# A change to a kernel

A Trainium2 kernel in raw Bass. Each change is traced through the code before it is run; then its result is given, and at the end why.

## The inputs

From the reference program:

~~~python
D_MODEL = 1024
BATCH = 1
SEQ = 512
DEPTH = 2
NORM_EPS = 1e-6
N_BUCKETS = 32
MAX_DISTANCE = 128
N_ATTN_HEADS = 8
SSM_HEADS = 8
SSM_HEAD_DIM = 64
SSM_D_INNER = SSM_HEADS * SSM_HEAD_DIM
SSM_GROUPS = 2
SSM_STATE = 128
SSM_CONV = 4
SSM_CHUNK = 128
SSM_CONV_CH = SSM_D_INNER + 2 * SSM_GROUPS * SSM_STATE
DSA_HEADS = N_ATTN_HEADS
DSA_HEAD_DIM = 64
IDX_HEADS = 4
IDX_DIM = 64
DSA_TOPK = 256
DSA_Q_BLOCK = 128
EVEN_SPLITS = (SSM_D_INNER, SSM_CONV_CH, SSM_HEADS, DSA_HEADS * DSA_HEAD_DIM, DSA_HEAD_DIM, DSA_HEAD_DIM, IDX_HEADS * IDX_DIM, IDX_DIM, IDX_HEADS)
EVEN_COLS = sum(EVEN_SPLITS)
EVEN_MIX = SSM_D_INNER + DSA_HEADS * DSA_HEAD_DIM
NSA_HEADS = N_ATTN_HEADS
NSA_KV_GROUPS = 2
NSA_HEAD_DIM = 128
NSA_KV_DIM = NSA_KV_GROUPS * NSA_HEAD_DIM
CMP_BLOCK = 32
CMP_STRIDE = 16
SEL_BLOCK = 64
SEL_TOPN = 16
WINDOW = 512
NSA_Q_BLOCK = 32
ODD_SPLITS = (NSA_HEADS * NSA_HEAD_DIM,) + (NSA_KV_DIM,) * 6 + (3 * NSA_HEADS,)
ODD_COLS = sum(ODD_SPLITS)
~~~

The reference program's inputs, by name, type and shape:

~~~text
x: float32 [1, 512, 1024]
rel_bias: float32 [32, 8]
attn_norm: float32 [2, 1024]
ffn_norm: float32 [2, 1024]
even_w_in: float32 [1, 1024, 2508]
even_conv_w: float32 [1, 4, 1024]
even_conv_b: float32 [1, 1024]
even_dt_bias: float32 [1, 8]
even_a_log: float32 [1, 8]
even_d_skip: float32 [1, 8]
even_ssm_norm: float32 [1, 512]
even_q_norm: float32 [1, 64]
even_k_norm: float32 [1, 64]
even_w_out: float32 [1, 1024, 1024]
odd_w_in: float32 [1, 1024, 2584]
odd_q_norm: float32 [1, 128]
odd_kc_norm: float32 [1, 128]
odd_ks_norm: float32 [1, 128]
odd_kw_norm: float32 [1, 128]
odd_cmp_pos_k: float32 [1, 32, 128]
odd_cmp_pos_v: float32 [1, 32, 128]
odd_cmp_k_w1: float32 [1, 4096, 128]
odd_cmp_k_w2: float32 [1, 128, 128]
odd_cmp_v_w1: float32 [1, 4096, 128]
odd_cmp_v_w2: float32 [1, 128, 128]
odd_w_out: float32 [1, 1024, 1024]
moe_router_group: float32 [2, 1024, 4]
moe_router_expert: float32 [2, 4, 1024, 8]
moe_w_gate: float32 [2, 32, 1024, 512]
moe_w_up: float32 [2, 32, 1024, 512]
moe_w_down: float32 [2, 32, 512, 1024]
~~~

## The kernel

This version passes the check below. Parts that the changes do not touch are left out, as marked.

~~~python
from contextlib import ExitStack, contextmanager
import numpy as np
import concourse.bass as bass
from concourse import mybir
F32 = mybir.dt.float32
BF16 = mybir.dt.bfloat16
I32 = mybir.dt.int32
ALU = mybir.AluOpType
ACT = mybir.ActivationFunctionType
AX = mybir.AxisListType
P = 128
SEQ, DM = 512, 1024
NT = SEQ // P
KD = DM // P
# ... lines 15 to 19 left out
BIAS_W = 2 * SEQ
TW = SEQ + P * (NT - 1)
SH, SD, SN, SG = 8, 64, 128, 2
DI = SH * SD
# ... lines 24 to 45 left out
C_OK = HEADS * OD
# ... lines 47 to 50 left out
NE = MG * EPG
FF = 512
NA = 2 * SEQ
CAP = 64
# ... lines 55 to 60 left out
EW = 2 * KD * FF + (FF // P) * DM
RING = 3
# ... lines 63 to 65 left out
O_X = RING * EW
O_HT = O_X + NT * DM
# ... lines 68 to 79 left out
def wait_apart(eng, *waits):
    waits = [(sem, value if isinstance(value, int) else eng.to_reg(value)) for sem, value in waits]
    if not isinstance(waits[0][1], int):
        eng.wait_ge(waits[0][0], 1)
    for sem, value in waits:
        eng.wait_ge(sem, value)
class Chain:
    def __init__(self, eng, sem):
        self.eng, self.sem, self.n, self.term = eng, sem, 0, None
# ... lines 89 to 95 left out
    def loose(self, ins):
# ... lines 97 to 103 left out
COUNTS_ON = {
# ... lines 105 to 108 left out
    "c_rows": ("abc_mm", 8), "cw1_in0": ("table_in", 32), "cw1_in1": ("ssm_gain_in", 16), "gl_exp": ("eac", 3),
    "hid_c": ("decay", 8), "kcT": ("z_silu", 4), "kc_ms": ("y_ms", 4), "kc_n": ("dA", 1), "kc_raw": ("a_exp", 1),
    "kc_rstd": ("y_rstd", 4), "kc_ss": ("acum", 1), "kc_turned": ("acum_mm", 1), "ok_n": ("mt", 8),
    "ok_out": ("tok_out", 6), "ok_turned": ("tok_turned", 6), "oq_n": ("qn", 4), "oq_out": ("qk_out", 5),
# ... lines 113 to 118 stand in the diff
    return COUNTS_ON[name][1] if name in COUNTS_ON else 0
class Env:
    def __init__(self, nc, ctx):
        self.nc, self.ctx, self.sems = nc, ctx, {}
    def sb(self, name, shape, dt=F32):
        return self.ctx.enter_context(self.nc.sbuf_tensor(name, shape, dt))
# ... lines 125 to 134 left out
def build(nc, ins, out):
    ctx = ExitStack()
    with ctx:
        ctx.enter_context(nc.allow_non_contiguous_dma(reason="small parameters, channels onto partitions"))
        env = Env(nc, ctx)
        sb, S = env.sb, env.s
        dram = lambda name, shape: nc.dram_tensor(name, shape, F32, kind="Internal").ap()
        arena = sb("arena", [P, ARENA])
        bank = [ctx.enter_context(nc.psum_tensor(f"bank{n}", [P, 512], F32)) for n in range(8)]
        def at(off, *dims):
            n = int(np.prod(dims))
            return split(arena[:, off:off + n], *dims) if len(dims) > 1 else arena[:, off:off + n]
        bias_row_d = dram("bias_row_d", [HEADS, BIAS_W])
        y_d = [dram(f"y_d{n}", [2 * NA, 512]) for n in range(2)]
        ident = sb("ident", [P, P])
# ... lines 150 to 181 left out
        xt = at(O_X, NT, DM)
# ... lines 183 to 212 left out
        def norm_diag(act, tag, i):
# ... lines 214 to 216 left out
            nc.scalar.activation(diag[:, i % 2], ident[:], ACT.Copy, scale=rstd[:, i:i + 1]).then_inc(S("diag"), 1)
# ... lines 218 to 231 left out
        def turn_evac(eng, tag, i, half, on_act=False):
# ... lines 233 to 245 left out
        TILES = tuple(range(NT))[::-1]
        score_bank = [bank[0], bank[1], bank[6], bank[7]]
        class Attention:
# ... lines 249 to 286 left out
            def done(self, eng):
                self.finished(eng, len(self.order) - 1)
# ... lines 289 to 348 left out
                    w, nk = min(P, u["L"]), len(self.tiles(u))
# ... lines 350 to 470 left out
        def outproj_act(act, tag, L):
            nt = f"m{L}n"
            def squares(half, i, n):
                act.wait_ge(S(f"{tag}_add"), past(f"{tag}_add") + n + 1)
                cs = slice(half * 512, (half + 1) * 512)
                nc.scalar.activation(rows[:, i, cs], xt[:, i, cs], ACT.Square, scale=DM ** -0.5,
                                     accum_out=(ss, ss1)[half][:, i:i + 1]).then_inc(S("mix_sq"), 1)
            def high_part(i):
                rows_ready(act, nt, i + 1)
                nc.scalar.activation(parts[0][i], rows[:, i, :], ACT.Copy).then_inc(S("m_hi"), 1)
# ... lines 481 to 492 left out
        def outproj_dve(dve, tag, L):
            nt = f"m{L}n"
            for half in range(2):
                for i in range(NT):
                    n = half * NT + i
                    dve.wait_ge(S(f"{tag}_mm"), past(f"{tag}_mm") + n + 1)
                    xs = xt[:, i if half else TILES[i], half * 512:(half + 1) * 512]
                    nc.vector.tensor_tensor(xs, xs, mix_bank(n)[:, :], ALU.add).then_inc(S(f"{tag}_add"), 1)
# ... lines 501 to 522 left out
        def middle_part(act, L, i):
            act.wait_ge(S("m_rest"), NT * L + i + 1)
            nc.scalar.activation(parts[1][i], rows[:, i, :], ACT.Copy).then_inc(S("m_mid"), 1)
# ... lines 526 to 543 left out
        O_QROWS = e0
# ... lines 545 to 572 left out
        brow = at(O_QROWS + BIAS_W, BIAS_W)
# ... lines 574 to 589 left out
        def load_chunk(sp, c, chunks, src, bufs, tag, done_jobs):
            nbuf = len(bufs)
            if c >= nbuf:
                sp.wait_ge(S(f"{tag}_mm"), past(f"{tag}_mm") + done_jobs[c - nbuf])
            off = 0
            for c0, n in chunks[c]:
                sp.dma_start(bufs[c % nbuf][:, :, off:off + n],
                             src[:, c0:c0 + n].rearrange("(k p) c -> p k c", p=P)).then_inc(S(f"{tag}_w{c}"), 16)
                off += n
        def even_sp(sp):
            for i in range(NT):
                sp.dma_start(xt[:, i, :], ins["x"][0, i * P:(i + 1) * P, :]).then_inc(S(f"x_in{i}"), 16)
# ... lines 602 to 605 left out
            sp.wait_ge(S("relb_ones"), 1)
# ... lines 607 to 619 left out
            sp.wait_ge(S("brow"), 2)
            sp.dma_start(bias_row_d, brow[0:HEADS, :]).then_inc(S("bias_out"), 16)
# ... lines 622 to 626 left out
            sp.dma_start(ssm_gain, bcast_rows(ins["even_ssm_norm"][0], DI)).then_inc(S("ssm_gain_in"), 16)
# ... lines 628 to 631 left out
        def load_bias(sp, done):
            src = bass.AP(bias_row_d.tensor, 0, [[1, P], [BIAS_W, HEADS], [1, TW]])
            sp.dma_start(T, src).then_inc(S(done), 16)
        def even_pe(pe):
# ... lines 636 to 674 left out
            def index_scores(i):
                if i == 1:
                    pe.wait_ge(S("ep_ev"), J_IK + 1)
                    pe.wait_ge(S("brow"), 2)
# ... lines 679 to 706 left out
            def queries(i):
# ... lines 708 to 710 left out
                else:
                    pe.wait_ge(*((S("tok_out"), 5) if i == 2 else (S("sq"), 3)))
# ... lines 713 to 744 left out
            for i in range(NT):
                if i < NT - 1:
                    queries(i + 1)
                if i >= 1:
                    pe.wait_ge(S("state"), i)
                    pe.wait_ge(S("sq"), 2)
# ... lines 751 to 754 left out
                if i < NT - 1:
# ... lines 756 to 760 left out
                    mm.then_inc(S("st_mm"), 1)
# ... lines 762 to 769 left out
                mm.then_inc(S("yd_mm"), 1)
# ... lines 771 to 791 left out
        def turn_queries(pe, i):
            pe.wait_ge(S("qn"), i + 1)
            if i == 0:
                pe.wait_ge(S("sq"), 4)
# ... lines 796 to 806 left out
        def even_act(act):
            for n in range(2):
                act.dma_start(acol[:, n, :], ins["attn_norm"][n].rearrange("(k p) -> p k", p=P)).then_inc(S("acol_in"), 16)
# ... lines 810 to 816 left out
            for half in range(2):
                act.wait_ge(S("bias_mm"), half + 1)
                nc.scalar.activation(brow[0:HEADS, half * 512:(half + 1) * 512], bank[4 + half][0:HEADS, :],
                                     ACT.Copy).then_inc(S("brow"), 1)
            def ev(n, dst, src, scale=1.0):
                act.wait_ge(S("ep_mm"), n + 1)
                return nc.scalar.activation(dst, src, ACT.Copy)
# ... lines 824 to 830 left out
            def score_relus(i):
                for h in range(IH):
# ... lines 833 to 836 left out
                    nc.scalar.activation(relu[:, u % 4, 0:L], bank[4 + u % 4][:, 0:L], ACT.Relu,
                                         scale=float(ID * IH) ** -0.5).then_inc(S("ix_relu"), 1)
            act.wait_ge(S("pads"), 1)
            for c in range(CT):
                if c < NT - 1:
                    score_relus(c + 1)
# ... lines 843 to 848 stand in the diff
                    act.wait_ge(S("conv"), c - 1)
                act.wait_ge(S("ep_ev"), n + 1)
                for k in range(TAPS):
                    nc.scalar.activation(tap[c % 2][:, k - 1, :] if k else xbcS[:, c, :], xbcT[:, c, k:k + SEQ], ACT.Copy,
# ... lines 853 to 858 stand in the diff
                for c in range(2 * i, 2 * i + 2):
                    act.wait_ge(S("conv"), c + 1)
                    nc.scalar.activation(xbcS[:, c, :], xbcS[:, c, :], ACT.Silu, bias=conv_b[:, c:c + 1]).then_inc(S("silu"), 1)
# ... lines 862 to 867 left out
            for i in range(NT):
                act.wait_ge(S("tok_turned"), i + 1)
                nc.scalar.activation(xtok[:, i, :], x_bank[i][:, :], ACT.Copy).then_inc(S("tok_out"), 1)
            for pair in range(2):
                act.wait_ge(S("tok_turned"), NT + pair + 1)
                nc.scalar.activation(btok[:, 2 * pair:2 * pair + 2, :], split(b_bank[pair][:, :], 2, SG * SN), ACT.Copy).then_inc(S("tok_out"), 1)
            act.wait_ge(S("ep_ev"), J_Q)
            nc.scalar.activation(kjunk, kvd[:, :, O_K:O_K + HD], ACT.Square).then_inc(S("sq"), 1)
            def decays(i):
                if i >= 2:
                    act.wait_ge(S("yd_mm"), i - 1)
# ... lines 879 to 887 left out
            def queries(i):
                act.wait_ge(S("ep_mm"), J_Q + i + 1)
                nc.scalar.activation(qrows[:, i, :], q_bank(i)[:, :], ACT.Copy).then_inc(S("ep_ev"), 1)
                nc.scalar.activation(junk[:, i, :], q_bank(i)[:, :], ACT.Square).then_inc(S("sq"), 1)
# ... lines 892 to 898 left out
            for i in range(NT):
# ... lines 900 to 904 left out
                act.wait_ge(S("y_gated"), i + 1)
# ... lines 906 to 909 left out
            nc.scalar.activation(k2, bank[6][:, :], ACT.Copy, scale=head_gain[:, 1:2]).then_inc(S("qk_out"), 1)
# ... lines 911 to 914 left out
        def even_pool(pool):
# ... lines 916 to 920 left out
            g_ = nc.gpsimd
            c(g_.memset(ident[:], 0.0)); c(g_.memset(ones[:], 1.0)); c(g_.memset(onesb[:], 1.0)); c(g_.memset(tri[:], 1.0))
            c(g_.memset(tri_strict[:], 1.0)); c(g_.memset(score_base[:], 0.0)); c(g_.memset(nhalf[:], -0.5))
            c(g_.memset(minus1[:], -1.0))
            c(g_.iota(iota32[:], [[1, NE]], base=0, channel_multiplier=0, allow_small_or_imprecise_dtypes=True))
            c(g_.iota(row_off[:], [[CAP, NE]], base=AWAY, channel_multiplier=0, allow_small_or_imprecise_dtypes=True))
            c(g_.iota(more_at[:], [[CAP, MORE]], base=CAP, channel_multiplier=0, allow_small_or_imprecise_dtypes=True))
            c(g_.iota(slots[:], [[1, CAP]], base=-AWAY, channel_multiplier=0, allow_small_or_imprecise_dtypes=True))
            c(g_.iota(y_row[:], [[2, 2], [4 * P, NT]], base=1, channel_multiplier=4, allow_small_or_imprecise_dtypes=True))
            c(g_.iota(half_row[:], [[1, 1]], base=0, channel_multiplier=1, allow_small_or_imprecise_dtypes=True))
            pool.wait_ge(S("pool_const"), steps)
            c(g_.affine_select(out=ident[:], in_=ident[:], compare_op=ALU.not_equal, fill=1.0, base=0,
                               pattern=[[-1, P]], channel_multiplier=1))
            c(g_.affine_select(out=tri[:], in_=tri[:], compare_op=ALU.is_ge, fill=0.0, base=0,
                               pattern=[[1, P]], channel_multiplier=-1))
            c(g_.affine_select(out=tri_strict[:], in_=tri_strict[:], compare_op=ALU.is_gt, fill=0.0, base=0,
                               pattern=[[1, P]], channel_multiplier=-1))
            c(g_.affine_select(out=score_base[:, SEQ - P:], in_=score_base[:, SEQ - P:], compare_op=ALU.is_ge, fill=NEG,
                               base=0, pattern=[[-1, P]], channel_multiplier=1))
            c(g_.memset(relb[:], 1.0))
            c(g_.tensor_scalar(half_row[:], half_row[:], float(CAP), -1.0, ALU.is_ge, ALU.add))
            pool.wait_ge(S("pool_const"), steps)
            g_.tensor_copy(identb[:], ident[:]).then_inc(S("consts"), 1)
# ... lines 944 to 949 stand in the diff
            for c in range(CT):
                pool.wait_ge(S("taps"), TAPS * (c + 1))
                for k in range(1, TAPS):
                    ins_ = g_.tensor_tensor(xbcS[:, c, :], xbcS[:, c, :], tap[c % 2][:, k - 1, :], ALU.add)
# ... lines 954 to 958 left out
            def head_norm(n, sums):
                pool.wait_ge(S("ssq"), n + 1)
                g_.tensor_scalar(sums, sums, 1.0 / HD, EPS, ALU.mult, ALU.add).then_inc(S("ssq_ms"), 1)
                pool.wait_ge(S("ssq_ms"), n + 1)
                half = split(nhalf[:, 0:sums.shape[1] * sums.shape[2]], sums.shape[1], sums.shape[2])
                g_.tensor_tensor(sums, sums, half, ALU.pow).then_inc(S("ssq_rstd"), 1)
            head_norm(0, ssq[:, :, HEADS:])
            for i in range(NT):
                head_norm(i + 1, ssq[:, i:i + 1, 0:HEADS])
                pool.wait_ge(S("y_sq"), 2 * i + 2)
                g_.tensor_scalar(ssg[:], ssg[:], 1.0 / (DI // SG), EPS, ALU.mult, ALU.add).then_inc(S("y_ms"), 1)
                pool.wait_ge(S("y_ms"), i + 1)
                g_.tensor_tensor(ssg[:], ssg[:], nhalf[:, 0:2], ALU.pow).then_inc(S("y_rstd"), 1)
# ... lines 972 to 974 left out
        def even_dve(dve, link):
            v_ = nc.vector
            dve.wait_ge(S("acol_in"), 32)
# ... lines 978 to 1012 left out
            def key_sums():
                dve.wait_ge(S("sq"), 1)
                v_.tensor_reduce(ssq[:, :, HEADS:HEADS + 1], kjunk, AX.X, ALU.add).then_inc(S("ssq"), 1)
            def query_sums(i):
                dve.wait_ge(S("sq"), i + 2)
                v_.tensor_reduce(ssq[:, i, 0:HEADS], split(junk[:, i, :], HEADS, HD), AX.X, ALU.add).then_inc(S("ssq"), 1)
            def scale_keys():
                dve.wait_ge(S("ssq_rstd"), 1)
                for q in range(2):
                    v_.tensor_tensor(krn[:, :, q * HD:(q + 1) * HD], kvd[:, :, O_K:O_K + HD],
                                     ssq[:, :, HEADS:HEADS + 1].broadcast_to((P, NT, HD)), ALU.mult).then_inc(S("kn"), 1)
# ... lines 1024 to 1027 left out
            def ssm_row(i):
                dve.wait_ge(S("y_rstd"), i + 1)
                for g in range(SG):
                    cs = slice(g * 256, (g + 1) * 256)
# ... lines 1032 to 1040 left out
            for i in range(NT):
# ... lines 1042 to 1049 left out
                for g in range(SG):
                    dve.wait_ge(S("decay"), 2 * i + g + 1)
                    sg_ = seg[i % 2][:, g]
                    v_.tensor_tensor(sg_, sg_, cbm[:, g:g + 1, :].broadcast_to((P, 4, P)), ALU.mult).then_inc(S("mt"), 1)
# ... lines 1054 to 1061 left out
                if i < NT - 1:
                    dve.wait_ge(S("st_mm"), i + 1)
# ... lines 1064 to 1076 left out
                dve.wait_ge(S("yd_mm"), i + 1)
                link(v_.tensor_tensor(y2, y2, bank[0][:, :], ALU.add))
                v_.tensor_tensor(y_t, y2, z[:, i, :], ALU.mult).then_inc(S("y_gated"), 1)
# ... lines 1080 to 1085 left out
        def flat(ap):
            return ap.rearrange("p a b -> p (a b)")
# ... lines 1088 to 1128 left out
        O_OW = 2 * EW
# ... lines 1130 to 1135 left out
        ow = [at(O_OW + n * KD * 512, KD, 512) for n in range(3)]
# ... lines 1137 to 1147 left out
        w_odd = ins["odd_w_in"][0]
        OD_CHUNKS = [[(C_OK, 512)], [(C_OK + 512, 256), (C_OK + 1024, 256)], [(C_OK + 768, 256), (C_OK + 1280, 256)],
                     [(C_GL, 3 * HEADS)], [(0, 512)], [(512, 512)]]
        K_C, K_K, K_V, K_G, K_Q, K_END = 0, 4, 8, 12, 13, 21
        OD_JOBS = [K_K, K_V, K_G, K_Q, K_Q + 4, K_END]
        def odd_sp(sp):
            sp.wait_ge(S("m_x"), 2 * NT)
# ... lines 1155 to 1162 left out
            for c in range(3, 6):
                load_chunk(sp, c, OD_CHUNKS, w_odd, ow, "op", OD_JOBS)
            sp.wait_ge(S("c_hid"), past("c_hid") + 1)
            load_bias(sp, "T_in1")
            sp.wait_ge(S("op_mm"), past("op_mm") + K_Q)
            sp.dma_start(o_wo[1], ins["odd_w_out"][0, :, 512:1024].rearrange("(k p) c -> p k c", p=P)).then_inc(S("oo_w1"), 16)
            sp.wait_ge(S("op_mm"), past("op_mm") + K_END)
# ... lines 1170 to 1184 stand in the diff
                if n >= 4:
                    pe.wait_ge(S("op_ev"), past("op_ev") + n - 3)
                for o, lhs, rhs in runs:
                    for k in range(KD):
                        mm = nc.tensor.matmul(o, lhs(k), rhs(k), start=(k == 0), stop=(k == KD - 1))
# ... lines 1190 to 1193 left out
            for j in range(4):
                job(K_C + j, [(bank[j][:, :], lambda k: ow[0][:, k, j * P:(j + 1) * P], lambda k: hT[:, k, :])])
            for c, first in ((1, K_K), (2, K_V)):
                pe.wait_ge(S(f"op_w{c}"), past(f"op_w{c}") + 32)
                for i in range(NT):
                    tokens(first + i, ow[c], i, 512)
# ... lines 1200 to 1259 left out
        def odd_act(act):
            for i in range(NT):
                act.wait_ge(S("m_x"), 2 * i + 2)
# ... lines 1263 to 1265 left out
            def ev(n, dst, src):
                act.wait_ge(S("op_mm"), past("op_mm") + n + 1)
                nc.scalar.activation(dst, src, ACT.Copy).then_inc(S("op_ev"), 1)
# ... lines 1269 to 1292 left out
            nc.scalar.activation(kc_rows, split(bank[4][0:NC, 0:OG * OD], OG, OD), ACT.Copy).then_inc(S("kc_raw"), 1)
            act.wait_ge(S("c_rows"), past("c_rows") + 2)
            act.wait_ge(S("vc_zero"), 1)
            nc.scalar.activation(vc[0:NC], split(bank[5][0:NC, 0:OG * OD], OG, OD), ACT.Copy).then_inc(S("kc_raw"), 1)
            ev_queries(1)
            act.wait_ge(S("kc_turned"), past("kc_turned") + 1)
            nc.scalar.activation(kcT, split(bank[7][:, 0:OG * NC], OG, NC), ACT.Copy, scale=qk_gain[:, 3:4]).then_inc(S("kcT"), 1)
            act.wait_ge(S("qscale"), past("qscale") + 1)
            for half in range(2):
                for i in range(NT):
                    n = NT * half + i
                    act.wait_ge(S("oq_turned"), past("oq_turned") + n + 1)
                    nc.scalar.activation(oqT[:, 4 * half:4 * half + 4, i * P:(i + 1) * P], split(bank[2 + n % 2][:, :], 4, P),
                                         ACT.Copy, scale=qk_gain[:, 0:1]).then_inc(S("oq_out"), 1)
            odd_att.act(act)
            outproj_act(act, "oo", 1)
        def odd_pool(pool):
            g_ = nc.gpsimd
            norm_pool(pool, "n2")
            g_.memset(vc, 0.0).then_inc(S("vc_zero"), 1)
            pool.wait_ge(S("opar_in"), past("opar_in") + 16 * 8)
            g_.tensor_scalar(qk_gain[:, 0:1], qk_gain[:, 0:1], OD ** -0.5, None, ALU.mult).then_inc(S("qscale"), 1)
            def head_rstd(n, done, cols):
                pool.wait_ge(S("oss"), past("oss") + done)
                o = oss[:, :, cols]
                g_.tensor_scalar(o, o, 1.0 / OD, EPS, ALU.mult, ALU.add).then_inc(S("oss_ms"), 1)
                pool.wait_ge(S("oss_ms"), past("oss_ms") + n)
                g_.tensor_tensor(o, o, split(nhalf[:, 0:4 * NT], NT, 4), ALU.pow).then_inc(S("oss_rstd"), 1)
# ... lines 1321 to 1323 left out
            g_.tensor_scalar(kc_ss[:], kc_ss[:], 1.0 / OD, EPS, ALU.mult, ALU.add).then_inc(S("kc_ms"), 1)
            pool.wait_ge(S("kc_ms"), past("kc_ms") + 1)
            g_.tensor_tensor(kc_ss[:], kc_ss[:], nhalf[0:NC, 0:OG], ALU.pow).then_inc(S("kc_rstd"), 1)
# ... lines 1327 to 1329 left out
        def odd_dve(dve, link):
# ... lines 1331 to 1346 left out
            for q in range(2):
                for g in range(OG):
                    src = cT[:, q, g, :]
                    win = bass.AP(src.tensor, src.offset, [list(src.ap[0]), [1, CB], [CS, NC]])
                    v_.tensor_tensor(blk[q][:, :, g * NC:(g + 1) * NC], win,
                                     posT[:, q, :].unsqueeze(2).broadcast_to((P, CB, NC)), ALU.add).then_inc(S("blk"), 1)
# ... lines 1353 to 1377 left out
            v_.tensor_reduce(kc_ss[:].unsqueeze(2), kc_sq, AX.X, ALU.add).then_inc(S("kc_ss"), 1)
            dve.wait_ge(S("kc_rstd"), past("kc_rstd") + 1)
            v_.tensor_tensor(kc_rows, kc_rows, kc_ss[:].unsqueeze(2).broadcast_to((NC, OG, OD)), ALU.mult).then_inc(S("kc_n"), 1)
# ... lines 1381 to 1417 left out
                            o_work, odd_weigh, odd_finish, before=even_att)
        weight = sb("weight", [P, 2, NT])
        r_rows = sb("r_rows", [P, 5 * NE])
# ... lines 1421 to 1426 stand in the diff
        xe = gain[:, 0:512]
        xeT = at(m0, 4, P); m0 += 512
        hidT = at(m0, 2, P); m0 += 256
        act_g = at(m0, FH); m0 += FH
        hid = at(m0, FH); m0 += FH
# ... lines 1432 to 1438 stand in the diff
        lgt = at(r0, NT, NR); r0 += NT * NR
        cand = at(r0, NT, EPG); r0 += NT * EPG
        eqs = at(r0, NT, EPG); r0 += NT * EPG
# ... lines 1442 to 1453 left out
        assert r0 <= O_ROUTE + DM
# ... lines 1455 to 1457 left out
        is_slot = at(r0, 2 * NT, 2, CAP)
# ... lines 1459 to 1461 left out
        assert r0 <= O_YB + RING * 512
# ... lines 1463 to 1470 left out
        def down_weights(sp, t, layer, e, u):
            src = ins["moe_w_down"][layer, bass.ds(e, 1)].rearrange("e (h p j) d -> p (e h) (j d)", h=2, j=2)
            sp.dma_start(wd[u].rearrange("p (h j) d -> p h (j d)", h=2), src).then_inc(S(f"{t}_wd{u}"), 16)
# ... lines 1474 to 1516 left out
        def scatter_y(t, layer, u, n):
            return nc.gpsimd.indirect_dma_start(
                out=y_d[layer][:, :], out_offset=bass.IndirectOffsetOnAxis(ap=slot_row[:, n:n + 1], axis=0),
                in_=yb[:, u, :], in_offset=None, bounds_check=2 * NA - 1, oob_is_err=False).then_inc(S(f"{t}_yout"), 16)
# ... lines 1521 to 1526 left out
        X_STEPS = 14
        def x_step(eng, x, j, step):
            eng.wait_ge(S(f"{x}_step"), j * X_STEPS + 1 + step)
# ... lines 1530 to 1549 left out
        def gate_up(pe, t, c, cu, u):
# ... lines 1551 to 1555 left out
            gate_up_mms(u, 1).then_inc(S(f"{t}_gu"), 1)
# ... lines 1557 to 1559 left out
        def down(pe, t, c, cu, u):
            pe.wait_ge(S(f"{t}_hT"), c + 2)
            pe.wait_ge(S(f"{t}_y"), c + 1)
            pe.wait_ge(S(f"{t}_wd{u}"), 16 * (cu + 1))
            down_mms(u).then_inc(S(f"{t}_dn"), 1)
# ... lines 1565 to 1567 left out
        def silu(act, t, c):
            act.wait_ge(S(f"{t}_gu"), c + 1)
            act.wait_ge(S(f"{t}_hid"), c + 1)
            nc.scalar.activation(act_g, bank[1][:, 0:FH], ACT.Silu).then_inc(S(f"{t}_g"), 1)
        def y_out(act, t, c, u):
            act.wait_ge(S(f"{t}_dn"), c + 2)
            act.wait_ge(S(f"{t}_yfree"), c + 1)
            nc.scalar.activation(yb[:, u, :], bank[3][:, :], ACT.Copy).then_inc(S(f"{t}_y"), 1)
# ... lines 1576 to 1582 left out
        def per_expert(eng, L, body, first=None):
            def one(e, cu, u, after):
                body(e, e + L * NE, cu + L * uses(u), u, after)
            for u in range(RING):
                one(u, 0, u, 2)
                if u == 0 and first:
                    first()
            with eng.Fori(1, TRIPS) as it:
                for u in range(RING):
                    one(it * RING + u, it, u, 2)
            for u in range(NE - RING * TRIPS):
                one(RING * TRIPS + u, TRIPS, u, NE - 1 - RING * TRIPS - u)
# ... lines 1595 to 1601 stand in the diff
            with eng.If(n > 0):
                fence(eng, t, layer)
                if first:
                    first()
                if body:
                    with eng.Fori(0, NX) as j:
                        with eng.If(n > j):
                            body(j)
                        with eng.Else():
                            eng.nop()
                        eng.nop()
                if last:
                    last(n)
            with eng.Else():
                if none:
                    none()
                else:
                    eng.nop()
            eng.nop()
        def moe_sp(sp, L, mixed, att):
# ... lines 1622 to 1624 left out
            sp.dma_start(gain[:], bcast_rows(ins["ffn_norm"][L, :], DM)).then_inc(S("gain_in"), 16)
# ... lines 1626 to 1632 left out
            att.done(sp)
# ... lines 1634 to 1640 left out
            sp.dma_start(wd[2][:, 0:2, :], down[0]).then_inc(S(f"{t}_wd2"), 16)
            sp.dma_start(wd[2][:, 2, :], down[1][:, 0]).then_inc(S("m_wdq"), 16)
            def next_weights(c, u):
                sp.wait_ge(S(f"{t}_guh"), c + 1 + L * NE)
                half_weights(sp, t, L, c + RING, u, 0)
                sp.wait_ge(S(f"{t}_gu"), c + 1 + L * NE)
                half_weights(sp, t, L, c + RING, u, 1)
                if u == 0 and isinstance(c, int) and c == 0:
                    sp.wait_ge(S(f"{t}_routed"), past("m_routed") + L + 1)
                    sp.dma_start(wd[2][:, 3, :], down[1][:, 1]).then_inc(S("m_wdq"), 16)
                sp.wait_ge(S(f"{t}_dn"), c + 2 + L * NE)
                down_weights(sp, t, L, c + RING, u)
            for u in range(RING):
                next_weights(u, u)
            with sp.Fori(1, TRIPS - 1) as it:
                for u in range(RING):
# ... lines 1657 to 1669 stand in the diff
            t, x = "m", f"mx{L}"
            pe.sem_inc(S(f"{x}_step"), 1)
            if L == 0:
                pe.sem_inc(S(f"{t}_dn"), 1)
                pe.sem_inc(S(f"{t}_hturn"), 1)
                pe.sem_inc(S(f"{t}_xturn"), 1)
                pe.sem_inc(S(f"{t}_picked"), 1)
# ... lines 1677 to 1693 left out
            def slot_names():
                pe.wait_ge(S(f"{t}_named"), L + 1)
                for n in range(2 * NT):
                    mm = nc.tensor.matmul(bank[5][:, 0:NE], flat(is_slot[:, n]), named[:, n, :],
                                          start=(n == 0), stop=(n == 2 * NT - 1))
                mm.then_inc(S(f"{t}_slots"), 1)
            def body(e, c, cu, u, after):
# ... lines 1701 to 1704 left out
                if after >= 1:
                    x_turn(pe, t, c + 1)
                if after >= 2:
                    pick_begin(pe, t, c + 2)
                hid_turn(pe, t, c)
                if after >= 2:
                    pick_end(pe, t, c + 2)
# ... lines 1712 to 1717 stand in the diff
                pick_rows()
                for n in range(2 * NT):
                    mm = nc.tensor.matmul(bank[5][:, 0:1], flat(x_slot[:, n]), y_row[:, n // NT, n % NT:n % NT + 1],
                                          start=(n == 0), stop=(n == 2 * NT - 1))
                mm.then_inc(S(f"{x}_step"), 1)
                x_step(pe, x, j, X_ROWS)
                turn_rows().then_inc(S(f"{x}_step"), 1)
# ... lines 1725 to 1728 left out
                gate_up_mms(0, 1).then_inc(S(f"{x}_step"), 1)
                x_step(pe, x, j, X_HID)
                turn_hidden().then_inc(S(f"{x}_step"), 1)
# ... lines 1732 to 1738 stand in the diff
                act.sem_inc(S(f"{t}_xT"), 1)
                act.sem_inc(S(f"{t}_y"), 1)
                act.sem_inc(S(f"{t}_rows"), 1)
                act.sem_inc(S(f"{t}_yfree"), RING)
# ... lines 1743 to 1747 left out
            def body(e, c, cu, u, after):
# ... lines 1749 to 1751 left out
                if after >= 1:
                    x_out(act, t, c + 1)
                if after >= 2:
                    rows_out(act, t, c + 2)
# ... lines 1756 to 1761 stand in the diff
                copy_picked().then_inc(S(f"{x}_step"), 1)
                x_step(act, x, j, X_TURN)
                copy_x().then_inc(S(f"{x}_step"), 1)
                x_step(act, x, j, X_GU)
# ... lines 1766 to 1783 stand in the diff
                pool.sem_inc(S(f"{x}_copied"), 1)
                scatter_y(x, L, 0, NE)
# ... lines 1786 to 1791 stand in the diff
            if L == 0:
                dve.sem_inc(S(f"{t}_hid"), 1)
                dve.sem_inc(S(f"{t}_hT"), 1)
            dve.wait_ge(S("norm_rstd"), NT * (ORDER[f"m{L}n"] + 1))
            dve.wait_ge(S("m_rmm"), past("m_rmm") + L + 1)
            link(v_.tensor_tensor(lgt, split(bank[3][:, 0:NT * NR], NT, NR), rstd[:].unsqueeze(2).broadcast_to((P, NT, NR)), ALU.mult))
            gl_, el_ = lgt[:, :, 0:MG], lgt[:, :, MG:].rearrange("p i (g e) -> p i g e", g=MG)
            def bc(ap, n):
                return ap.unsqueeze(2).broadcast_to((P, NT, n))
            def first_max(vals, n, mx, onehot):
                link(v_.tensor_reduce(mx.unsqueeze(2), vals, AX.X, ALU.max))
                link(v_.tensor_tensor(eqs[:, :, 0:n], vals, bc(mx, n), ALU.is_equal))
                link(v_.scalar_tensor_tensor(cand[:, :, 0:n], eqs[:, :, 0:n], -100.0,
                                             iota32[:, 0:n].unsqueeze(1).broadcast_to((P, NT, n)), ALU.mult, ALU.add))
                link(v_.tensor_reduce(small[:, 11, :].unsqueeze(2), cand[:, :, 0:n], AX.X, ALU.min))
                link(v_.tensor_tensor(onehot, cand[:, :, 0:n], bc(small[:, 11, :], n), ALU.is_equal))
            first_max(gl_, MG, small[:, 4, :], oh_g)
            pg = prod[:, 0:NT, :].rearrange("p i (e g) -> p i e g", g=MG)
            link(v_.tensor_tensor(pg, el_.rearrange("p i g e -> p i e g"), oh_g.unsqueeze(2).broadcast_to((P, NT, EPG, MG)), ALU.mult))
            link(v_.tensor_reduce(es.unsqueeze(3), pg, AX.X, ALU.add))
# ... lines 1812 to 1814 left out
            by_expert = lambda ap: ap.unsqueeze(2).broadcast_to((P, NT, MG, EPG))
# ... lines 1816 to 1827 left out
            dve.sem_inc(S(f"{t}_d"), 1)
# ... lines 1829 to 1848 left out
            link(v_.tensor_scalar(over, pos, float(CAP - AWAY), None, ALU.is_ge))
# ... lines 1850 to 1852 left out
            link.loose(v_.tensor_scalar(blk_rows[:], slots[:], float(AWAY + NE * CAP), None, ALU.add))
            link(v_.tensor_tensor(dest_f[:], base, xbase, ALU.add))
            link.loose(v_.tensor_tensor(named, ohf, flat(y_row[:]).unsqueeze(2).broadcast_to((P, 2 * NT, NE)), ALU.mult))
            for r in range(2):
                ins_ = v_.tensor_tensor(is_slot[:, :, r, :], pos.unsqueeze(2).broadcast_to((P, 2 * NT, CAP)),
                                        slots[:].unsqueeze(1).broadcast_to((P, 2 * NT, CAP)), ALU.is_equal)
# ... lines 1859 to 1861 left out
            link(v_.tensor_reduce(small[:, 7, :].unsqueeze(2), small[:, 0:4, :].rearrange("p g i -> p i g"), AX.X, ALU.add))
            link(v_.tensor_scalar(small[:, 9, :], small[:, 8, :], 1.0, None, ALU.add))
            link(v_.tensor_tensor(small[:, 9, :], small[:, 9, :], small[:, 7, :], ALU.mult))
            link(v_.reciprocal(weight[:, 0, :], small[:, 9, :]))
            link(v_.tensor_tensor(weight[:, 1, :], weight[:, 0, :], small[:, 8, :], ALU.mult))
            rows_of_slots(dve, link, slot_row[:, 0:NE], bank[5][:, 0:NE], row_f, no_row,
                          (S(f"{t}_slots"), L + 1)).then_inc(S(f"{t}_slot_rows"), 1)
            dve.wait_ge(S(f"{t}_slot_rows"), L + 1)
            link(v_.tensor_tensor(cmpx, xend.unsqueeze(1).broadcast_to((P, NX, NE)), iota32[:, 0:NX].unsqueeze(2).broadcast_to((P, NX, NE)), ALU.is_le))
            link(v_.tensor_reduce(more_f[:, 1:].unsqueeze(2), cmpx, AX.X, ALU.add))
# ... lines 1872 to 1882 stand in the diff
                dve.wait_ge(S(f"{x}_step"), j * X_STEPS + 1)
                more_link.enter(j, 5)
                for r in range(2):
                    same = v_.tensor_tensor(x_slot[:, :, r, :], dest_f[:].unsqueeze(2).broadcast_to((P, 2 * NT, CAP)),
                                            blk_rows[:].unsqueeze(1).broadcast_to((P, 2 * NT, CAP)), ALU.is_equal)
                    (more_link if r else more_link.loose)(same)
                more_link(v_.tensor_scalar(blk_rows[:], blk_rows[:], float(CAP), None, ALU.add))
                v_.tensor_tensor(pick, x_slot[:, 0:NT, 0, :], x_slot[:, NT:, 0, :], ALU.add).then_inc(S(f"{x}_step"), 1)
                x_step(dve, x, j, X_PICKED)
                rows_of_slots(dve, more_link, slot_row[:, NE:NE + 1], bank[5][:, 0:1], x_row_f, x_no_row,
                              (S(f"{x}_step"), 1)).then_inc(S(f"{x}_step"), 1)
                more_link.leave(NX)
                x_step(dve, x, j, X_G)
# ... lines 1896 to 1908 stand in the diff
            even_sp(sp)
            moe_sp(sp, 0, "eo", even_att)
            odd_sp(sp)
            moe_sp(sp, 1, "oo", odd_att)
            for i in range(NT):
                sp.wait_ge(S("m_x"), 2 * NT + 2 * i + 2)
                sp.dma_start(out[0, i * P:(i + 1) * P, :], xt[:, i, :]).then_inc(S("out"), 16)
# ... lines 1916 to 1960 left out
~~~

## The check

Each version is built for the chip and then run in the instruction-level simulator with its race detector on. The run must end, and the outputs must be finite and agree with the reference within bounds. A version can fail by a data race, a semaphore race, a deadlock, NaN or inf, wrong values, a read of memory that it has not written, or a refusal by the build. The simulator fills memory that was never written with NaN and refuses most reads of bytes that still belong to an earlier tile. The race detector takes semaphore waits and drains, with what follows from them, as order. Queue order serves between TensorE's matmuls and transposes, except in the row-tile case below; on another engine it does not order a compute instruction's write after an earlier compute instruction's read, whatever the distance. It also counts as data races, when nothing orders them, two engines on one PSUM bank and 32-partition quadrant, reads included; two matmuls from different row tiles of one tiling mode into one bank and quadrant; and two Pool instructions in which different Q7 cores both read or both write the same 16 partitions, the cores being counted from each operand's start partition. A wait on an engine's compute instruction covers its earlier compute instructions. Most reads of SBUF or PSUM bytes last written under another tensor's name are refused, padding included.

## Change 1, to the kernel above

~~~diff
--- before.py
+++ after.py
@@ -113,6 +113,8 @@
     "oq_turned": ("qk_turned", 5), "oss": ("ssq", 5), "oss_ms": ("ssq_ms", 5), "oss_rstd": ("ssq_rstd", 5),
     "qscale": ("hgain", 1),
     "m_rw": ("bias_out", 16), "m_rmm": ("bias_mm", 2), "m_oh": ("conv", 8),
+    "zeros": ("pads", 1), "y_zero": ("acol_in", 32), "m_fin": ("yd_mm", 4), "m_lturn": ("st_mm", 3), "m_lT": ("sq", 5),
+    "m_lones": ("y_gated", 4), "mx0_yin": ("brow", 2), "mx1_yin": ("relb_ones", 1),
     "m_cnt": ("ix_mm", 12), "m_routed": ("selm", 3),
 }
 def past(name):
@@ -843,6 +845,10 @@
                 n = J_XBC + c
                 ev(n, xbcT[:, c, TAPS - 1:], bank[n % 4][:, :]).then_inc(S("ep_ev"), 1)
                 if c == 0:
+                    act.wait_ge(S("zeros"), past("zeros") + 1)
+                    for q in range(2):
+                        act.dma_start(y_d[q].rearrange("(p a r) c -> p a (r c)", p=P, a=4),
+                                      z.rearrange("p i c -> p (i c)").unsqueeze(1).broadcast_to((P, 4, NT * DI))).then_inc(S("y_zero"), 16)
                     act.wait_ge(S("par_in"), 16 * 12)
                     act.wait_ge(S("bias_out"), 16)
                 if c >= 2:
@@ -853,6 +859,7 @@
                                          scale=conv_w[:, k, c:c + 1]).then_inc(S("taps"), 1)
                 if c == CT // 2:
                     softplus(act)
+            act.wait_ge(S("y_zero"), past("y_zero") + 32)
             for i in range(NT):
                 n = J_Z + i
                 ev(n, z[:, i, :], bank[n % 4][:, :]).then_inc(S("ep_ev"), 1)
@@ -944,6 +951,7 @@
             g_.sem_inc(S("relb_ones"), 1)
             g_.memset(xbcT[:, :, 0:TAPS - 1], 0.0).then_inc(S("pads"), 1)
             norm_pool(pool, "n0")
+            g_.memset(z, 0.0).then_inc(S("zeros"), 1)
             pool.wait_ge(S("par_in"), 16 * 12)
             g_.tensor_scalar(head_gain[:, 0:1], head_gain[:, 0:1], HD ** -0.5, None, ALU.mult).then_inc(S("hgain"), 1)
             sums = 0
@@ -1170,15 +1178,15 @@
             sp.dma_start(o_wo[0], ins["odd_w_out"][0, :, 0:512].rearrange("(k p) c -> p k c", p=P)).then_inc(S("oo_w0"), 16)
         def odd_early(sp):
             sp.wait_ge(S("m_dn"), RING * TRIPS + 1)
-            load_chunk(sp, 0, OD_CHUNKS, w_odd, ow, "op", OD_JOBS)
+            for c in range(2):
+                load_chunk(sp, c, OD_CHUNKS, w_odd, ow, "op", OD_JOBS)
         def odd_next(sp):
-            sp.wait_ge(S(f"m_yin{NT - 1}"), 16)
-            for c in range(1, 3):
-                load_chunk(sp, c, OD_CHUNKS, w_odd, ow, "op", OD_JOBS)
+            sp.wait_ge(S("m_fin"), past("m_fin") + NT)
+            load_chunk(sp, 2, OD_CHUNKS, w_odd, ow, "op", OD_JOBS)
         def odd_pe(pe):
-            pe.wait_ge(S("m_yin0"), 16)
+            pe.wait_ge(S("m_x"), 2)
             for _ in range(3):
-                nc.tensor.matmul(bank[7][:, :], ident[:], wd[1][:, 0, 0:512], start=True, stop=True)
+                nc.tensor.matmul(bank[0][:, :], ident[:], wd[1][:, 0, 0:512], start=True, stop=True)
             turn_pe(pe, "n2")
             turned(pe, "n2")
             def job(n, runs):
@@ -1421,6 +1429,7 @@
         more_i = sb("more_i", [P, 1 + NX], I32)
         dest_f = sb("dest_f", [P, 2 * NT])
         blk_rows = sb("blk_rows", [P, CAP])
+        other_w = sb("other_w", [P, 2, NT])
         m0 = O_ROWS + 2 * HB
         pick = split(half_of(at(m0, NT * CAP // 2)), NT, CAP); m0 += NT * CAP // 2
         place = at(m0, NT, NE); m0 += NT * NE
@@ -1432,7 +1441,12 @@
         O_YB = m0
         yb = at(m0, RING, 512); m0 += RING * 512
         assert m0 <= O_ROWS + NT * DM
-        y_rows = at(O_HT, 2, NT, DM)
+        y_rows = at(0, 2, NT, DM)
+        O_LAST = 2 * EW + 2 * KD * FF
+        last_k = at(O_LAST, 2 * NT, CAP)
+        last_w = at(O_LAST + 2 * NT * CAP, NT, 2, CAP)
+        last_T = at(O_LAST + 4 * NT * CAP, NT * P)
+        last_n = at(O_LAST + 4 * NT * CAP + NT * P, 3, 2 * NT)
         wgu = [at(u * EW, 2, KD, FF) for u in range(RING)]
         wd = [at(u * EW + 2 * KD * FF, FF // P, DM) for u in range(RING)]
         r0 = O_ROUTE
@@ -1595,7 +1609,7 @@
         def uses(u):
             return TRIPS + (1 if u < NE - RING * TRIPS else 0)
         def fence(eng, t, L):
-            eng.wait_ge(S(f"{t}_yout"), 16 * NE * (L + 1))
+            eng.wait_ge(S(f"{t}_yout"), 16 * (NE - 1) * (L + 1))
         def further(eng, t, layer, body, first=None, last=None, none=None):
             eng.wait_ge(S("m_routed"), past("m_routed") + layer + 1)
             n = eng.value_load(more_i[0:1, 0:1], min_val=0, max_val=NX)
@@ -1657,13 +1671,25 @@
                     next_weights(it * RING + u, u)
             for u in range(NE - RING * TRIPS):
                 next_weights(RING * (TRIPS - 1) + u, u)
+            def fetch(done):
+                for i in range(NT):
+                    sp.dma_start(y_rows[:, :, i, :], y_d[L].rearrange("(t k h) c -> t k (h c)", k=2, h=2)[i * P:(i + 1) * P]).then_inc(S(done(i)), 16)
+            sp.wait_ge(S(f"{t}_gu"), L * NE + NE - 1)
+            fence(sp, t, L)
+            fetch(lambda i: f"{t}_yin{i}")
             if L == 0:
                 odd_early(sp)
+            def fetched():
+                for i in range(NT):
+                    sp.wait_ge(S(f"{t}_yin{i}"), 16 * (L + 1))
             def body(j):
                 sp.wait_ge(S(f"{x}_step"), j * X_STEPS + 1)
                 e = sp.value_load(more_i[0:1, bass.ds(j + 1, 1)], min_val=0, max_val=NE - 1)
                 weights(sp, x, L, e, 0)
-            further(sp, t, L, body, last=lambda n: wait_apart(sp, (S(f"{x}_step"), n * X_STEPS + 1)))
+            def fetch_anew(n):
+                wait_apart(sp, (S(f"{x}_step"), n * X_STEPS + 1))
+                fetch(lambda i: f"{x}_yin")
+            further(sp, t, L, body, first=fetched, last=fetch_anew)
             if L == 0:
                 odd_next(sp)
         def moe_pe(pe, L):
@@ -1712,6 +1738,11 @@
                 if isinstance(c, int) and c == L * NE + 2:
                     pe.wait_ge(S("m_wdq"), 32 * (L + 1))
                 down(pe, t, c, cu, u)
+                if after == 1:
+                    pe.wait_ge(S("m_lones"), past("m_lones") + L + 1)
+                    for i in range(NT):
+                        mm = nc.tensor.transpose(bank[7][:, i * P:(i + 1) * P], last_w[:, i].rearrange("p h s -> p (h s)"), ident[:])
+                    mm.then_inc(S("m_lturn"), 1)
             per_expert(pe, L, body)
             def more(j):
                 x_step(pe, x, j, X_ONES)
@@ -1732,7 +1763,15 @@
                 x_step(pe, x, j, X_HT)
                 pe.wait_ge(S(f"{x}_wd0"), 16 * (j + 1))
                 down_mms(0).then_inc(S(f"{x}_step"), 1)
-            further(pe, t, L, more)
+            further(pe, t, L, more, last=lambda n: wait_apart(pe, (S(f"{x}_step"), n * X_STEPS + 1)))
+            pe.wait_ge(S("m_lT"), past("m_lT") + L + 1)
+            pe.wait_ge(S(f"{t}_y"), L * NE + NE + 1)
+            for i in range(NT):
+                for h in range(2):
+                    cs = slice(h * CAP, (h + 1) * CAP)
+                    mm = nc.tensor.matmul(bank[2 * i + h][:, :], last_T[cs, i * P:(i + 1) * P], yb[cs, (NE - 1) % RING, :],
+                                          start=True, stop=True)
+                mm.then_inc(S("m_fin"), 1)
         def moe_act(act, L):
             t, x = "m", f"mx{L}"
             if L == 0:
@@ -1756,6 +1795,9 @@
                 if isinstance(c, int) and c == L * NE:
                     act.wait_ge(S(f"{t}_routed"), past("m_routed") + L + 1)
                 y_out(act, t, c, u)
+                if after == 1:
+                    act.wait_ge(S("m_lturn"), past("m_lturn") + L + 1)
+                    nc.scalar.activation(last_T, bank[7][:, :], ACT.Copy).then_inc(S("m_lT"), 1)
             per_expert(act, L, body)
             def more(j):
                 x_step(act, x, j, X_SLOTS)
@@ -1766,18 +1808,16 @@
                 nc.scalar.activation(act_g, bank[1][:, 0:FH], ACT.Silu).then_inc(S(f"{x}_step"), 1)
                 x_step(act, x, j, X_DN)
                 nc.scalar.activation(yb[:, 0, :], bank[3][:, :], ACT.Copy).then_inc(S(f"{x}_step"), 1)
-            further(act, t, L, more, last=lambda n: wait_apart(act, (S(f"{x}_step"), n * X_STEPS + 1)),
-                    none=lambda: fence(act, t, L))
-            for i in range(NT):
-                act.dma_start(y_rows[:, :, i, :], y_d[L].rearrange("(t k h) c -> t k (h c)", k=2, h=2)[i * P:(i + 1) * P]).then_inc(S(f"{t}_yin{i}"), 16)
+            further(act, t, L, more)
         def moe_pool(pool, L):
             t, x = "m", f"mx{L}"
             mix_pool(pool, L)
             pool.wait_ge(S(f"{t}_slot_rows"), L + 1)
-            for e in range(NE):
+            pool.wait_ge(S("y_zero"), past("y_zero") + 32)
+            for e in range(NE - 1):
                 pool.wait_ge(S(f"{t}_y"), L * NE + e + 2)
                 scatter_y(t, L, e % RING, e)
-                pool.wait_ge(S(f"{t}_yout"), 16 * (L * NE + e + 1))
+                pool.wait_ge(S(f"{t}_yout"), 16 * (L * (NE - 1) + e + 1))
                 pool.sem_inc(S(f"{t}_yfree"), 1)
             def more(j):
                 x_step(pool, x, j, X_COPIED)
@@ -1786,6 +1826,8 @@
                 pool.wait_ge(S(f"{x}_yout"), 16 * (j + 1))
                 pool.sem_inc(S(f"{x}_step"), 1)
             further(pool, t, L, more)
+            pool.wait_ge(S("m_fin"), past("m_fin") + NT * (L + 1))
+            pool.sem_inc(S(f"{t}_yfree"), 1)
         def moe_dve(dve, L, link):
             t, x = "m", f"mx{L}"
             v_ = nc.vector
@@ -1872,11 +1914,27 @@
             link(v_.tensor_copy(more_f[:, 0:1], xend[:, NE - 1:NE]))
             link(v_.tensor_scalar(more_i[:], more_f, float(NE - 1), None, ALU.min))
             dve.sem_inc(S(f"{t}_routed"), 1)
+            def last_ones(c):
+                dve.wait_ge(S(f"{t}_dn"), c + 1)
+                shifted, low, keep = (last_n[:, n] for n in range(3))
+                link(v_.tensor_scalar(shifted, dest_f[:], float(CAP), None, ALU.add))
+                link(v_.tensor_tensor(last_k, shifted.unsqueeze(2).broadcast_to((P, 2 * NT, CAP)),
+                                      blk_rows[:].unsqueeze(1).broadcast_to((P, 2 * NT, CAP)), ALU.is_equal))
+                link(v_.tensor_tensor(last_k, last_k, flat(weight[:]).unsqueeze(2).broadcast_to((P, 2 * NT, CAP)), ALU.mult))
+                for r in range(2):
+                    (link if r else link.loose)(v_.tensor_tensor(last_w[:, :, r, :], last_k[:, 0:NT], last_k[:, NT:], ALU.add))
+                dve.sem_inc(S("m_lones"), 1)
+                link(v_.tensor_scalar(low, shifted, float(NE * CAP), None, ALU.is_lt))
+                link(v_.tensor_scalar(keep, shifted, float((NE + 1) * CAP), None, ALU.is_ge))
+                link(v_.tensor_tensor(keep, keep, low, ALU.add))
+                link(v_.tensor_tensor(flat(other_w[:]), keep, flat(weight[:]), ALU.mult))
             def body(e, c, cu, u, after):
                 if after >= 2:
                     ones_for(dve, t, c + 2, e + 2)
                 hidden(dve, t, c)
                 hid_out(dve, t, c)
+                if after == 1:
+                    last_ones(c)
             per_expert(dve, L, body)
             more_link = Chain(dve, S(f"{x}_chain"))
             def more(j):
@@ -1896,13 +1954,22 @@
                 nc.vector.tensor_tensor(hid, act_g, bank[1][:, FH:2 * FH], ALU.mult).then_inc(S(f"{x}_step"), 1)
                 x_step(dve, x, j, X_HTURN)
                 nc.vector.tensor_copy(hidT, split(bank[2][:, 0:2 * P], 2, P)).then_inc(S(f"{x}_step"), 1)
-            further(dve, t, L, more)
-            for i in range(NT):
+            further(dve, t, L, more, last=lambda n: dve.wait_ge(S(f"{x}_yin"), past(f"{x}_yin") + 16 * NT))
+            def add_fetched(i):
                 dve.wait_ge(S(f"{t}_yin{i}"), 16 * (L + 1))
                 for k in range(2):
-                    v_.scalar_tensor_tensor(xt[:, i, :], y_rows[:, k, i, :], weight[:, k, i:i + 1], xt[:, i, :],
-                                            ALU.mult, ALU.add).then_inc(S(f"{t}_x"), 1)
-                    dve.wait_ge(S(f"{t}_x"), 2 * NT * L + 2 * i + k + 1)
+                    link(v_.scalar_tensor_tensor(xt[:, i, :], y_rows[:, k, i, :], other_w[:, k, i:i + 1], xt[:, i, :],
+                                                 ALU.mult, ALU.add))
+            def add_last(i):
+                dve.wait_ge(S("m_fin"), past("m_fin") + NT * L + i + 1)
+                for h in range(2):
+                    xs = xt[:, i, h * 512:(h + 1) * 512]
+                    v_.tensor_tensor(xs, xs, bank[2 * i + h][:, :], ALU.add).then_inc(S(f"{t}_x"), 1)
+            add_fetched(0)
+            for i in range(1, NT):
+                add_fetched(i)
+                add_last(i - 1)
+            add_last(NT - 1)
         block = ctx.enter_context(nc.Block())
         @block.sync
         def _(sp):
~~~

### Trace

1. The hunks in order.
 - COUNTS_ON: new names continue older semaphores (zeros on pads, y_zero on acol_in, m_fin on yd_mm, m_lturn on st_mm, m_lT on sq, m_lones on y_gated, the mx yins on brow and relb_ones).
 - even_act and even_pool: Pool zeroes `z`, ACT copies it to both `y_d`, and `z` is written only after that.
 - odd_early/odd_next: ow[1] is loaded earlier, ow[2] after m_fin.
 - odd_pe: warm-up moves to bank[0] after m_x 2.
 - Buffers: `other_w`, y_rows at 0, last_* in slot 2's down weights.
 - fence: NE-1 scatters. SP does the fetch, and again after further blocks.
 - PE: transposes into bank[7], then eight final matmuls into banks 0 to 7.
 - ACT: last_T copy, old fetch removed. Pool: one scatter fewer, late yfree.
 - DVE: last_ones, split final adds.

2. NE and the ring. The loop bodies pass after=2, so two experts must remain after `Fori(1, TRIPS)`. The group sum over `small[:, 0:4, :]` suggests four groups. NE=32, TRIPS=10 fits, with tail experts 30 (u=0, after=1) and 31 (u=1). `(NE - 1) % RING` is then 1. Further blocks write `yb[:, 0, :]`, a different slot from the one the final matmuls read.

3. Zero fill. y_d is [2048, 512]; p=128, a=4 gives r=4 and runs of 2048 floats. z is 4*512=2048 floats repeated 4 times, so shapes match. ACT waits zeros at 1+1=2, and pads supplied the first 1. y_zero adds 32 to acol_in's 32; waits are for 64, the full total. Could these DMAs satisfy DVE's `acol_in` 32 early? ACT issues them after an ep_mm wait; those products need hT, which should need DVE past its opening acol_in wait. The hT path is partly unseen. ACT waits 64 before writing z, and Pool waits 64 before scattering. Whether z's bytes have another user before the memset lies in omitted lines.

4. Slot 2 memory. EW = 8192+4096 = 12288 words. ow[0] and ow[1] cover wgu[2], and ow[2] covers wd[2] at 2*EW+8192, which is O_LAST. The last_* tiles take 512+512+512+24 = 1560 of 4096 words. last_ones runs with c=30 and waits m_dn 31: one initial plus experts 0 to 29. Expert 29 is the last user of slot 2. In layer 1, c=62 waits 63 = 1+32+30, also right. odd_early waits the same 31 and touches only wgu[2].

5. Does the ow[2] load overwrite last_n while DVE still reads it? `sem_inc(S("m_lones"), 1)` comes before low and keep. But m_fin needs m_y 33, hence expert 31's down, hence its m_hT, which DVE produces after last_ones. A wait on that DVE instruction covers its earlier ones, and PE's last_T reads precede m_fin too. Ordered.

6. Fetch into y_rows, words 0 to 8191, which is wgu[0]. SP waits m_gu 31, so gate-up of expert 30, slot 0's last, is done. The fence waits 16*31, and Pool scatters 31. With overflow, `fetched` waits each yin before slot 0 is loaded again. fetch_anew follows n*X_STEPS+1, which Pool raises after its yout wait. DVE waits 2+64 or 1+64. The four DMAs share one semaphore but only the full total is waited for. Expert 30's y does not depend on SP's later work, so no cycle arises.

7. Values. `slots[s]` is s-AWAY, so blk_rows[s] = NE*CAP+s. A row of expert 31 has dest 31*64+pos; adding 64 gives 2048+pos and matches. low keeps shifted < 2048, keep takes shifted >= 2112, so expert 31 alone is excluded from other_w. This assumes xbase is 0 without overflow; its line is left out. Omitted rows in y_d read as zero, so 0 times NaN does not occur. blk_rows moves only later, in `more`.

8. DVE chain. last_k, its product, then a loose and a linked last_w, with the sem_inc after the link. The same `link` form precedes the routed increment, where link must wait for completion; its body is unseen. All operands are 128-partition fp32 in SBUF.

9. Layout of the final product. half_row is -1 for partitions below 64 and 0 above, so partitions are (h s), as in is_slot. The transpose of `last_w[:, i]` is [128, 128], four of them filling bank[7] exactly. The matmul takes K=64 at partition 64h for both operands and writes 128x512. Do row tiles 0 and 64 collide? Outputs go to bank 2i+h, eight distinct banks, one writer each.

10. Banks before the final matmuls. m_y 33 covers ACT's bank[3] read, m_lT covers bank[7], and m_hT covers DVE's bank[2] and bank[1] reads. In overflow, PE waits all steps. Is bank[7] idle when the transposes start? Printed expert work uses banks 1, 2, 3 and 5; the pick and x_turn banks are left out.

11. yfree. RING+31 per layer plus the late one after m_fin keeps 32 per layer. Expert 31 needs 32 <= 3+31. Pool's last wait needs PE, ACT and DVE work already reachable. The transposes wait m_lones, and last_ones waits only downs through 29, so no deadlock.

12. Final adds. m_fin is 4+4L+i+1, incremented on the h=1 matmul, which covers h=0 since MATMULs complete in program order (the Trainium skill, "TensorE: Matmul & The Clock Gate"). m_x still rises by two per tile, in tile order, so waits 2i+2 and 2*NT hold. `link` serialises the two updates of add_fetched, and add_last(i-1) follows them.

13. After the block, DVE still reads banks up to 7 while PE moves on. The warm-up uses bank[0] after m_x 2, when add_last(0) is complete. turn_pe for n2 then starts per tile; its banks are left out. If tile i lands in banks 2i and 2i+1, m_x 2i+2 protects them; a tile 0 in bank 4 would race with add_last(2). The C jobs on banks 0 to 3 need every tile turned, hence m_x 8. No printed line shows a conflict.

14. Weighing. No printed line yields a fault. The riskiest new access is PE's reuse of all eight banks against DVE's late reads; `pe.wait_ge(S("m_x"), 2)` closes bank[0], and the turn's banks stay unseen. The last_* area is closed by the m_dn and m_fin waits. A data race in those unseen banks ranks first among possible faults, xbase values second. The forecast is a pass.

Verdict before the run: it passes the check (chance of passing: 72 in 100).

### Result

The version passed the check. It also gave the right result on a Trainium2 chip.

## Why change 1 passed

A near version failed with a data race:

~~~text
RaceCondition: Single-core race (core 0)
READ(arena) without proper synchronization with prior op WRITE(arena) which is Activation instruction #22, but this READ is only synchronized with Activation instructions through #15.
Prior Instruction I-4592 : ACT Activation wait:S[ep_mm]>=6 out=[dt.float32@arena_set+7171:[[49152, 128], [1, 512]]] in=[dt.float32@bank1_set:[[512, 128], [1, 512]], 0, 1, 0] func=ActivationFunctionType.Copy  update:S[ep_ev]++1
[cut]
~~~

From that version to this one:

~~~diff
--- before.py
+++ after.py
@@ -847,6 +847,6 @@
                 if c == 0:
                     act.wait_ge(S("zeros"), past("zeros") + 1)
-                    for n in range(2):
-                        act.dma_start(y_d[n].rearrange("(p a r) c -> p a (r c)", p=P, a=4),
+                    for q in range(2):
+                        act.dma_start(y_d[q].rearrange("(p a r) c -> p a (r c)", p=P, a=4),
                                       z.rearrange("p i c -> p (i c)").unsqueeze(1).broadcast_to((P, 4, NT * DI))).then_inc(S("y_zero"), 16)
                     act.wait_ge(S("par_in"), 16 * 12)
@@ -1764,5 +1764,5 @@
                 pe.wait_ge(S(f"{x}_wd0"), 16 * (j + 1))
                 down_mms(0).then_inc(S(f"{x}_step"), 1)
-            further(pe, t, L, more)
+            further(pe, t, L, more, last=lambda n: wait_apart(pe, (S(f"{x}_step"), n * X_STEPS + 1)))
             pe.wait_ge(S("m_lT"), past("m_lT") + L + 1)
             pe.wait_ge(S(f"{t}_y"), L * NE + NE + 1)
@@ -1956,14 +1956,19 @@
                 nc.vector.tensor_copy(hidT, split(bank[2][:, 0:2 * P], 2, P)).then_inc(S(f"{x}_step"), 1)
             further(dve, t, L, more, last=lambda n: dve.wait_ge(S(f"{x}_yin"), past(f"{x}_yin") + 16 * NT))
-            for i in range(NT):
+            def add_fetched(i):
                 dve.wait_ge(S(f"{t}_yin{i}"), 16 * (L + 1))
                 for k in range(2):
                     link(v_.scalar_tensor_tensor(xt[:, i, :], y_rows[:, k, i, :], other_w[:, k, i:i + 1], xt[:, i, :],
                                                  ALU.mult, ALU.add))
-            for i in range(NT):
+            def add_last(i):
                 dve.wait_ge(S("m_fin"), past("m_fin") + NT * L + i + 1)
                 for h in range(2):
                     xs = xt[:, i, h * 512:(h + 1) * 512]
                     v_.tensor_tensor(xs, xs, bank[2 * i + h][:, :], ALU.add).then_inc(S(f"{t}_x"), 1)
+            add_fetched(0)
+            for i in range(1, NT):
+                add_fetched(i)
+                add_last(i - 1)
+            add_last(NT - 1)
         block = ctx.enter_context(nc.Block())
         @block.sync
~~~

The easiest place to break is the zero fill placed inside ACT's channel loop. There `n = J_XBC + c` is set before the two DMAs and used after them, in `act.wait_ge(S("ep_ev"), n + 1)`. That wait orders the tap reads of `xbcT` after ACT's own write of it. This version loops with `for q in range(2)`, so `n` survives.

The near version looped with `for n in range(2)`, which left `n` at 1, so at c = 0 the wait became `ep_ev` 2. The message's writer waits `ep_mm` 6, so J_XBC is 5 and the right wait is 6. Its output, arena offset 7171 with 512 columns, fits `xbcT[:, c, TAPS - 1:]` starting three words in. It is ACT instruction #22, and the read was ordered only through #15. The message does not print the reader; it is likely the first tap Activation at c = 0.

The rule comes from the message and the check: queue order on ACT does not stand for a wait. The Trainium skill's VectorE page also says AWS's compiler gives a same-engine read-after-write a semaphore. The near version on a chip: not run.

The later reuse holds too. PE waits `m_lT` and `m_y` before the final products, and the added `last=` wait covers the overflow blocks. `m_fin` orders the final adds after the products.

The trace in hindsight. Step 3 was where the deciding point lay: it checked the zero fill's shapes, `zeros` and `y_zero`, but never followed `n` from `n = J_XBC + c` across the new loop to `ep_ev`, so the real risk was not closed. Steps 4, 5, 6, 10, 11 and 12 close the slot, bank and counter reuse with counts that hold on recount. Step 2 guessed NE = 32. Steps 3, 7, 8, 10 and 13 rested on left-out lines: other users of `z`, `xbase`, the body of `link`, the remaining bank users, and the banks of `turn_pe`. The result settles these only as far as the checked runs reach them; whether those runs entered the overflow blocks is not printed.

To carry over. When a Python loop is inserted between the assignment of an index and a semaphore wait built from it, check that its loop variable does not rebind that index, and recompute the wait's value after the loop.
